# A change to a kernel

A Trainium2 kernel in Tile. Each change is traced through the code before it is run; then its result is given, and at the end why.

## The inputs

From the reference program:

~~~python
D_MODEL = 1024
BATCH = 1
SEQ = 512
DEPTH = 1
GRID_W = 64
CTX_LEN = 256
N_HEADS = 4
D_KEY = D_MODEL // 2
D_VAL = D_MODEL
HEAD_K = D_KEY // N_HEADS
HEAD_V = D_VAL // N_HEADS
DECAY_RANK = 16
DECAY_TAU = 16.0
CHUNK = 64
D_CONV = D_MODEL
CONV_W = 3
D_FF = ((-(-8 * D_MODEL // 3)) + 255) // 256 * 256
EPS = 1e-6
IN_SPLITS = (D_KEY, D_KEY, D_VAL, D_VAL, 2 * DECAY_RANK, D_CONV, D_CONV, D_CONV, D_MODEL, D_MODEL)
N_IN = sum(IN_SPLITS)
kernel_name = "hybrid_gla_shortconv_dit_block"
_drawn_inputs = setup_inputs
def setup_inputs(seed: int = 0) -> dict:
    key = jax.random.key(seed)
    ks = jax.random.split(key, 20)
    nrm = lambda k, shape, s: jax.random.normal(k, shape, jnp.float32) * s
    return {
        "x": nrm(ks[0], (BATCH, SEQ, D_MODEL), 1.0),
        "c": nrm(ks[1], (BATCH, D_MODEL), 1.0),
        "ctx": nrm(ks[2], (BATCH, CTX_LEN, D_MODEL), 1.0),
        "c_ctx": nrm(ks[3], (D_MODEL,), 1.0),
        "w_ada": nrm(ks[4], (DEPTH, D_MODEL, 6 * D_MODEL), 0.5 * D_MODEL ** -0.5),
        "b_ada": nrm(ks[5], (DEPTH, 6 * D_MODEL), 0.01),
        "g_mix": 1.0 + nrm(ks[6], (DEPTH, D_MODEL), 0.02),
        "w_in": nrm(ks[7], (DEPTH, D_MODEL, N_IN), D_MODEL ** -0.5),
        "w_dec_up": nrm(ks[8], (DEPTH, 2, DECAY_RANK, D_KEY), DECAY_RANK ** -0.5),
        "b_dec": nrm(ks[9], (DEPTH, 2, D_KEY), 0.1),
        "g_head": 1.0 + nrm(ks[10], (DEPTH, HEAD_V), 0.02),
        "w_gla_out": nrm(ks[11], (DEPTH, D_VAL, D_MODEL), D_VAL ** -0.5),
        "w_conv": nrm(ks[12], (DEPTH, CONV_W, D_CONV), CONV_W ** -0.5),
        "w_conv_out": nrm(ks[13], (DEPTH, D_CONV, D_MODEL), D_CONV ** -0.5),
        "w_mix_out": nrm(ks[14], (DEPTH, D_MODEL, D_MODEL), D_MODEL ** -0.5),
        "g_ffn": 1.0 + nrm(ks[15], (DEPTH, D_MODEL), 0.02),
        "w_ffn_in": nrm(ks[16], (DEPTH, D_MODEL, 2 * D_FF), D_MODEL ** -0.5),
        "w_ffn_out": nrm(ks[17], (DEPTH, D_FF, D_MODEL), D_FF ** -0.5),
        "g_final": 1.0 + nrm(ks[18], (D_MODEL,), 0.02),
    }
def setup_inputs(seed=0):
    import zlib
    import numpy as np
    out = dict(_drawn_inputs(seed))
    spreads = {}
    factors = {'ctx': 14.554,
     'c_ctx': 22.611,
     'b_ada': 4.45,
     'g_mix': 6.622,
     'w_dec_up': 3.214,
     'b_dec': 64.0,
     'g_head': 176.717,
     'g_ffn': 64.0,
     'g_final': 23.818}
    for name, (base, spread) in spreads.items():
        noise = np.random.default_rng([zlib.crc32(name.encode()), seed]).standard_normal(out[name].shape)
        drawn = base * np.exp(spread * noise) if base else spread * noise
        out[name] = __import__('jax').numpy.asarray(drawn.astype(out[name].dtype))
    for name, factor in factors.items():
        out[name] = (out[name] * factor).astype(out[name].dtype)
    return out
~~~

## The kernel

This version passes the check below. Parts that the changes do not touch are left out, as marked.

~~~python
from contextlib import ExitStack
import concourse.bass as bass
import concourse.tile as tile
from concourse import mybir
from concourse._compat import with_exitstack
from concourse.masks import make_identity
F32 = mybir.dt.float32
F32R = mybir.dt.float32r
BF16 = mybir.dt.bfloat16
U8 = mybir.dt.uint8
AF = mybir.ActivationFunctionType
ALU = mybir.AluOpType
PSUM = bass.MemoryType.PSUM
P = 128
D = 1024
KT = D // P
T = 512
TC = 256
NT = T // P
NC_ = TC // P
H = 4
HV = 256
CH = 64
DFF = 2816
FT = DFF // P
EPS = 1e-6
INV_TAU = 1.0 / 16.0
QSCALE = 128.0 ** -0.5
ORDER0 = "17 B 3 B 4 B 6 B 9 B 1 F0 5 B 1 kt0 1 A 4 F1 kv0 4 kt1 1 A 1 A 2 kv1 3 A 3 o 8 A 13 ot"
ORDER = "10 B 1 B 2 B 6 B 9 B 4 B F0 17 kt0 F1 A 2 kv0 2 kt1 11 kv1 A A 1 A A 2 o 33 ot"
ORDER3 = "3 B 4 B 3 B 12 B 4 B B 9 F1 F0 11 kt0 5 kv0 2 kt1 11 kv1 13 o 10 ot"
CQ, CK, CV, CG, CD = 0, 512, 1024, 2048, 3072
CCB, CCC, CCH, CGA, CGB = 3104, 4128, 5152, 6176, 7200
R_GM, R_GF, R_BA, R_GH, R_BD, R_WC, R_N = 0, 8, 16, 64, 66, 74, 98
@with_exitstack
def hybrid_block(ctx: ExitStack, tc: tile.TileContext, x, c, ctxt, c_ctx, w_ada, b_ada, g_mix, w_in,
                 w_dec_up, b_dec, g_head, w_gla_out, w_conv, w_conv_out, w_mix_out, g_ffn,
                 w_ffn_in, w_ffn_out, g_final, out):
    nc = tc.nc
# ... lines 40 to 42 left out
    cst = ctx.enter_context(tc.tile_pool(name="cst", bufs=1))
    wp = ctx.enter_context(tc.tile_pool(name="wp", bufs=3))
    up = ctx.enter_context(tc.tile_pool(name="up", bufs=1))
    sm = ctx.enter_context(tc.tile_pool(name="sm", bufs=4))
    ps = ctx.enter_context(tc.tile_pool(name="ps", bufs=8, space=PSUM))
    NU = 10
    NX = 29
    G3 = 4
    def u2(name, dt=F32, shape=(P, 512)):
        return up.tile(list(shape), dt, tag="u2", name=name, bufs=NU)
    def uv(name, dt=F32, shape=(P, 512)):
        return up.tile(list(shape), dt, tag="uv", name=name, bufs=6)
    def hbig(name):
        t = [up.tile([P, 4, T], F32R, tag="hb", name=f"{name}{i}", bufs=4) for i in range(4)]
        return t[:2], t[2:]
    def uh(name, dt=F32, shape=(P, 512)):
        return up.tile(list(shape), dt, tag="uh", name=name, bufs=8)
    def uo(name, dt=F32, shape=(P, 512)):
        return up.tile(list(shape), dt, tag="uo", name=name, bufs=8)
    def ux(name, dt=F32, shape=(P, 512)):
        return ep.tile(list(shape), dt, tag="ux", name=name, bufs=NX)
    def bank(name, shape=(P, 512)):
        return ps.tile(list(shape), F32, tag="ps", name=name, bufs=3)
    def gbank(name, shape=(P, 512)):
        return ps.tile(list(shape), F32, tag="pg", name=name, bufs=5)
    pinned = [False]
    def pin(ins):
        if pinned[0]:
            tc.keep_in_program_order(ins)
    class Pinned:
        def __init__(self, engine):
            self.engine = engine
        def __getattr__(self, op):
            return lambda *a, **k: pin(getattr(self.engine, op)(*a, **k))
    act_, dve = Pinned(nc.scalar), Pinned(nc.vector)
    def f32(ap):
        return ap.bitcast(F32)
    def split(src, hi, lo):
        act_.copy(hi, src)
        dve.tensor_sub(lo, src, f32(hi))
    def raw_unit(src, name):
        a, b = src.shape[0] // P, src.shape[1]
        r = wp.tile([P, a, b], F32, tag="raw", name=f"r_{name}", bufs=4)
        nc.sync.dma_start(r, src.rearrange("(a p) b -> p a b", p=P))
        return r
    def split_raw(r, name):
        shp = list(r.shape)
        hi = wp.tile(shp, F32R, tag="whi", name=f"h_{name}", bufs=4)
        lo = wp.tile(shp, F32R, tag="wlo", name=f"l_{name}", bufs=4)
        split(r, hi, lo)
        return hi, lo
    class Slab:
        def __init__(self, w, c0, n, name, k0=0, k1=KT):
            per = 1024 // n
            self.u = []
            for k in range(k0, k1, per):
                e = min(k + per, k1)
                hl = split_raw(raw_unit(w[k * P:e * P, c0:c0 + n], f"{name}_{k}"), f"{name}_{k}")
                self.u += [(hl, i) for i in range(e - k)]
            self.k0 = k0
        def at(self, k, cs):
            (hi, lo), i = self.u[k - self.k0]
            return hi[:, i, cs], lo[:, i, cs]
    def pe_pin(ins):
        if pinned[0]:
            tc.keep_in_program_order(ins)
    def mm(*a, **k):
        pe_pin(nc.tensor.matmul(*a, **k))
    def tr(*a):
        pe_pin(nc.tensor.transpose(*a))
    def mm3(o, a, b, start, stop):
        mm(o, a[0], b[0], start=start, stop=False)
        mm(o, a[0], b[1], start=False, stop=False)
        mm(o, a[1], b[0], start=False, stop=stop)
    def rstd_of(ss, n, width, name):
        r = sm.tile([P, n], F32, tag=f"rs{n}", name=f"rs_{name}")
        act_.activation(r, ss, AF.Sqrt, bias=eps, scale=1.0 / width)
        dve.reciprocal(r, r)
        return r
    c_rows = cst.tile([16, P], F32, name="c_rows")
    nc.sync.dma_start(c_rows[0:8, :], c.rearrange("o (r f) -> (o r) f", f=P))
    nc.sync.dma_start(c_rows[8:16, :], c_ctx.rearrange("(r f) -> r f", f=P))
    ident = cst.tile([P, P], F32, name="ident")
    make_identity(nc, ident)
    vrow = u2("vrow")
    vec = cst.tile([P, R_N], F32, name="vec")
    def small_vectors():
        for r0, src in ((R_GM, g_mix), (R_GF, g_ffn), (R_BA, b_ada), (R_GH, g_head)):
            n = src.shape[1] // P
            nc.sync.dma_start(vrow[r0:r0 + n, :P], src.rearrange("o (r f) -> (o r) f", f=P))
        nc.sync.dma_start(vrow[R_BD:R_BD + 8, :P], b_dec[0].rearrange("d (r f) -> (d r) f", f=P))
        nc.sync.dma_start(vrow[R_WC:R_WC + 24, :P], w_conv[0].rearrange("d (r f) -> (d r) f", f=P))
    eps = cst.tile([P, 1], F32, name="eps")
    nc.vector.memset(eps, EPS)
    ones = cst.tile([P, P], F32R, name="ones")
    smask = cst.tile([P, TC + T], BF16, name="smask")
    nc.vector.memset(smask, 1.0)
    nc.vector.memset(smask.rearrange("p (n c) -> p n c", c=CH)[:, :, 0:1], 0.0)
    zeros = cst.tile([P, T], BF16, name="zeros")
    nc.vector.memset(zeros, 0.0)
    masks = []
    for d in range(2):
        m = u2(f"m{d}")
        if d == 0:
            nc.vector.memset(m[:, P:2 * P], 1.0)
            nc.vector.tensor_copy(ones, m[:, P:2 * P])
        s = 1 if d == 0 else -1
        nc.gpsimd.memset(m, 1.0)
        nc.gpsimd.affine_select(out=m[:, :P], in_=m[:, :P], compare_op=ALU.is_ge, fill=0.0, base=0,
                                pattern=[[s, P]], channel_multiplier=-s)
        mk = cst.tile([P, NT, P], U8, name=f"mask{d}")
        for s_ in range(NT):
            nc.vector.tensor_copy(mk[:, s_, :], m[:, :P])
        masks.append(mk)
    TP = []
    for d in range(2):
        t = cst.tile([P, NT, P], F32, name=f"TP{d}")
        nc.vector.memset(t, 0.0)
        TP.append(t)
    cps = bank("cps")
    nc.tensor.transpose(cps[:, :16], c_rows, ident[:16, :16])
    c2 = cst.tile([P, 16], F32, name="c2")
    nc.scalar.activation(c2, cps[:, :16], AF.Silu)
    root = sm.tile([P, 1], F32, tag="ss", name="root")
    nc.scalar.activation(root, c2[:, 0:1], AF.Sqrt, bias=eps, scale=0.0)
    c2v = c2.rearrange("p (s k) -> p k s", s=2)
    hp = tc.alloc_tile_pool(name="hp", bufs=1)
    cw = u2("cw", F32, (P, KT, 32))
    nc.vector.memset(cw, 0.0)
    nc.vector.tensor_copy(cw[:, :, 0:2], c2v)
    sel = hp.tile([P, 2, 2], F32, name="sel")
    for s_ in range(2):
        nc.vector.tensor_add(sel[:, s_, :], ident[:, 32 * s_:32 * s_ + 2], ident[:, 64 + 32 * s_:66 + 32 * s_])
    xsT = hp.tile([P, KT, T], F32, name="xsT")
    def token_load(i):
        if i < NT:
            xt = hp.tile([P, D], F32, tag="xt", name=f"xt{i}", bufs=4)
            nc.sync.dma_start(xt, x[i * P:(i + 1) * P, :])
        else:
            xt = wp.tile([P, D], F32, tag="raw", name=f"xt{i}", bufs=4)
            nc.sync.dma_start(xt, ctxt[(i - NT) * P:(i - NT + 1) * P, :])
        return xt
    def normed(i, xt):
        junk = u2(f"junk{i}", BF16, (P, D))
        ss = sm.tile([P, 1], F32, tag="ss", name=f"ss{i}")
        act_.activation(junk, xt, AF.Square, accum_out=ss)
        dve.tensor_scalar_mul(xt, xt, rstd_of(ss, 1, D, f"x{i}"))
    def turn(i, xt, dst, j):
        for hh_ in range(2):
            tp = gbank(f"xtp{i}_{hh_}", (P, 4, P))
            for k in range(4):
                tr(tp[:, k, :], xt[:, (hh_ * 4 + k) * P:(hh_ * 4 + k + 1) * P], ident)
            (act_.copy if hh_ == 0 else dve.tensor_copy)(dst[hh_][:, :, j * P:(j + 1) * P], tp)
    modT = cst.tile([P, KT, 2, 2], F32, name="modT")
    gs = cst.tile([P, KT, 2], F32, name="gs")
    def ada_load(hf):
        us = []
        for k in range(KT):
            src = w_ada[k * P:(k + 1) * P, :2 * D].rearrange("p (s f) -> p s f", s=2)[:, :, hf * 512:(hf + 1) * 512]
            if hf == 0:
                ts = [(uo if s_ else uh)(f"wa{k}{s_}") for s_ in range(2)]
                for s_ in range(2):
                    nc.sync.dma_start(ts[s_], src[:, s_, :])
            else:
                if k % 2 == 0:
                    t = wp.tile([P, 2, 512], F32, tag="raw", name=f"wa1{k}", bufs=4)
                else:
                    t = hp.tile([P, 2, 512], F32, tag="wa", name=f"wa1{k}", bufs=4)
                nc.sync.dma_start(t, src)
                ts = [t[:, s_, :] for s_ in range(2)]
            us.append(ts)
        return us
    def ada_rows(hf, us):
        rows = gbank(f"ada{hf}")
        for k in range(KT):
            for s_ in range(2):
                g_ = 64 * (k % 2) + 32 * s_
                mm(rows[g_:g_ + 32, :], cw[:, k, :], us[k][s_], start=k < 2, stop=k >= KT - 2)
        rsb = u2(f"adar{hf}")
        dve.tensor_copy(rsb, rows)
        return rsb
    hhi, hlo = hbig("h")
    h = [(hhi[k // 4][:, k % 4, :], hlo[k // 4][:, k % 4, :]) for k in range(KT)]
    hc = []
    def mod_split(src, f, j, hi, lo):
        g_, sh = gs[:, f, j:j + 1], modT[:, f, 0, j:j + 1]
        act_.activation(hi, src, AF.Identity, scale=g_, bias=sh)
        dve.tensor_scalar(src, src, g_, sh, ALU.mult, ALU.add)
        dve.tensor_sub(lo, src, f32(hi))
    def mod_cols(hf, rsb):
        cp = gbank(f"adac{hf}")
        for i in range(4):
            mm(cp[:, 4 * i:4 * i + 4], rsb[:, i * P:(i + 1) * P], sel.rearrange("p s c -> p (s c)"), start=True, stop=True)
        fs = slice(4 * hf, 4 * hf + 4)
        ba = vec[:, R_BA:R_BA + 2 * KT].rearrange("p (s f) -> p f s", s=2)
        dve.tensor_tensor(modT[:, fs], cp[:, 0:16].rearrange("p (f s c) -> p f s c", f=4, s=2),
                          ba[:, fs, :].unsqueeze(3).broadcast_to([P, 4, 2, 2]), ALU.add)
        dve.scalar_tensor_tensor(gs[:, fs, :], modT[:, fs, 1, :], 1.0,
                                 vec[:, R_GM + 4 * hf:R_GM + 4 * hf + 4].unsqueeze(2).broadcast_to([P, 4, 2]), ALU.add, ALU.mult)
    def modulate(f):
        mod_split(xsT[:, f, :], f, 0, *h[f])
    def wdu_load():
        wraw = u2("wraw")
        whi_ = u2("wdhi", F32R)
        for d in range(2):
            for r in range(4):
                nc.sync.dma_start(wraw[d * 64 + r * 16:d * 64 + r * 16 + 16, :], w_dec_up[0, d])
        return wraw, whi_
    def wdu_split(wraw, whi_):
        dve.tensor_copy(whi_, wraw)
        for d in range(2):
            a = d * 64
            dve.tensor_copy(wdu[a:a + 32, :], f32(whi_)[a:a + 32, :])
            dve.tensor_sub(wdu[a + 32:a + 64, :], wraw[a + 32:a + 64, :], f32(whi_)[a + 32:a + 64, :])
    wdu = cst.tile([P, 512], F32R, name="wdu")
    ddT = cst.tile([P, TC + T], F32R, name="ddT")
    def proj(slab, j, name, rhs=None, lo=0, n=T, o=None):
        o = bank(name) if o is None else o
        for _ in proj_steps(slab, j, o, rhs, lo, n):
            pass
        return o
    def proj_steps(slab, j, o, rhs=None, lo=0, n=T):
        rhs = rhs or h
        for k in range(KT):
            if k:
                yield
            mm3(o[:, lo:lo + n], slab.at(k, slice(j * P, (j + 1) * P)),
                (rhs[k][0][:, lo:lo + n], rhs[k][1][:, lo:lo + n]), k == 0, k == KT - 1)
    def run(steps):
        for _ in steps:
            pass
    pr = [dict(v=[None] * (NC_ + NT)) for _ in range(H)]
    stv = [u2(f"st{i}", F32, (P, 4, P)) for i in range(2)]
    def v_load(hd, q):
        return raw_unit(w_in[q * 512:(q + 1) * 512, CV + hd * HV:CV + (hd + 1) * HV], f"v{hd}_{q}")
    def v_split(hd, q, r):
        hi, lo = split_raw(r, f"v{hd}_{q}")
        pr[hd].setdefault("vw", []).extend((hi[:, i, :], lo[:, i, :]) for i in range(4))
    def kq_load(hd, q):
        t = wp.tile([P, 4, 256], F32, tag="raw", name=f"r_kq{hd}_{q}", bufs=4)
        nc.sync.dma_start(t[:, :, 0:P], w_in[q * 512:(q + 1) * 512, CK + hd * P:CK + (hd + 1) * P].rearrange("(a p) b -> p a b", p=P))
        nc.sync.dma_start(t[:, :, P:], w_in[q * 512:(q + 1) * 512, CQ + hd * P:CQ + (hd + 1) * P].rearrange("(a p) b -> p a b", p=P))
        return t
    def slab_split(store, key, q, r, name):
        if key not in store:
            store[key] = Slab.__new__(Slab)
            store[key].u, store[key].k0 = [], 0
        hl = split_raw(r, name)
        store[key].u += [(hl, i) for i in range(4)]
    def kq_split(hd, q, r):
        slab_split(pr[hd], "kq", q, r, f"kq{hd}_{q}")
    def v_tile(hd, i):
        units = pr[hd]["vw"]
        o = bank(f"v{hd}_{i}")
        for k in range(KT):
            yield
            a = hc[k] if i < NC_ else h[k]
            j = (i if i < NC_ else i - NC_) * P
            mm3(o[:, :HV], (a[0][:, j:j + P], a[1][:, j:j + P]), units[k], k == 0, k == KT - 1)
        v_done(hd, i, o)
    def v_done(hd, i, o):
        if i % 2 == 0:
            pr[hd]["vt", i // 2] = uv(f"v{hd}_{i // 2}", F32R, (P, 2, HV)), u2(f"vl{hd}_{i // 2}", F32R, (P, 2, HV))
        t = tuple(w_[:, i % 2, :] for w_ in pr[hd]["vt", i // 2])
        split(o[:, :HV], *t)
        pr[hd]["v"][i] = t
        if hd == 0:
            st = stv[i // 4][:, i % 4, :].rearrange("p (d m l r) -> p d m l r", d=2, m=2, l=2)
            ddr = o[:, HV:HV + 32].rearrange("p (d r) -> p d r", d=2)
            ddh = sm.tile([P, 2, 16], F32R, tag="ddh", name=f"ddh{i}", bufs=2)
            act_.copy(ddh, ddr)
            act_.copy(st[:, :, :, 0, :], f32(ddh).unsqueeze(2).broadcast_to([P, 2, 2, 16]))
            dve.tensor_tensor(st[:, :, :, 1, :], ddr.unsqueeze(2).broadcast_to([P, 2, 2, 16]),
                              f32(ddh).unsqueeze(2).broadcast_to([P, 2, 2, 16]), ALU.subtract)
    def k_tile(hd, ctx_):
        if "kT" not in pr[hd]:
            pr[hd]["kT"] = gp.tile([P, TC + T], F32, tag="kT", name=f"kT{hd}", bufs=2)
        kT = pr[hd]["kT"]
        if ctx_:
            o = bank(f"kc{hd}")
            yield
            yield from proj_steps(pr[hd]["kq"], 0, o, hc, 0, TC)
            act_.copy(kT[:, :TC], o[:, :TC])
        else:
            o = bank(f"kl{hd}")
            yield
            yield from proj_steps(pr[hd]["kq"], 0, o)
            act_.copy(kT[:, TC:], o)
    def q_tile(hd):
        o = bank(f"q{hd}")
        yield
        yield from proj_steps(pr[hd]["kq"], 1, o)
        pr[hd]["qT"] = gp.tile([P, T], F32, tag="qT", name=f"qT{hd}", bufs=2)
        dve.tensor_scalar_mul(pr[hd]["qT"], o, QSCALE)
    def ddt(a, e):
        tp = gbank(f"ddt{a}")
        for i in range(a, e):
            tr(tp[:, (i - a) * P:(i - a + 1) * P], stv[i // 4][:, i % 4, :], ident)
        dve.tensor_copy(ddT[:, a * P:e * P], tp[:, :(e - a) * P])
    NW = HV + 32
    def w0_load(p_):
        r = hp.tile([P, 2, NW + 256], F32, tag="wr", name=f"r_w0{p_}", bufs=3)
        for d0, c0, n in ((0, CV, HV), (HV, CD, 32), (NW, CK, P), (NW + P, CQ, P)):
            nc.sync.dma_start(r[:, :, d0:d0 + n], w_in[p_ * 256:(p_ + 1) * 256, c0:c0 + n].rearrange("(a p) b -> p a b", p=P))
        return r
    def w0_at(k, a, e):
        return tuple(w_[:, k % 2, a:e] for w_ in w0[k // 2])
    def gather_v(os, src, k):
        for i, o in enumerate(os):
            mm3(o[:, :NW], tuple(w_[:, i * P:(i + 1) * P] for w_ in src[k]), w0_at(k, 0, NW), k == 0, k == KT - 1)
    def gather(o, c0, src, k, n=T):
        mm3(o[:, :n], w0_at(k, c0, c0 + P), tuple(w_[:, :n] for w_ in src[k]), k == 0, k == KT - 1)
    w0 = []
    def warm(n):
        for _ in range(n):
            mm(vo[0], zeros[:, :P], zeros, start=True, stop=True)
    vo = [bank(f"v0_{NC_}")]
    was = [ada_load(0)]
    xts = [token_load(i) for i in range(NT)]
    small_vectors()
    wrs = [w0_load(p_) for p_ in range(2)]
    was.append(ada_load(1))
    wrs += [w0_load(p_) for p_ in range(2, 4)]
    wdu_ = wdu_load()
    lat = (xsT[:, :4, :], xsT[:, 4:, :])
    pinned[0] = True
    rsb = ada_rows(0, was[0])
    normed(0, xts[0])
    vps = bank("vps")
    tr(vps[:, :R_N], vrow[:R_N, :P], ident[:R_N, :R_N])
    dve.tensor_copy(vec, vps[:, :R_N])
    mod_cols(0, rsb)
    for i in range(NT):
        if i + 1 < NT:
            normed(i + 1, xts[i + 1])
        warm(3)
        turn(i, xts[i], lat, i)
    warm(6)
    def w0_split(p_):
        w0.append(split_raw(wrs[p_], f"w0{p_}"))
    modulate(0)
    w0_split(0)
    for f in range(1, 4):
        modulate(f)
    w0_split(1)
    wdu_split(*wdu_)
    vo += [(bank if i < 3 else gbank)(f"v0_{NC_ + i}") for i in range(1, NT)]
    ko, qo = gbank("kl0"), gbank("q0")
    def mod_ctx(f):
        t = uh(f"hc{f}", F32R, (P, 2, TC))
        mod_split(xcT[f // 4][:, f % 4, :], f, 1, t[:, 0, :], t[:, 1, :])
        hc.append((t[:, 0, :], t[:, 1, :]))
    def gather_kq(k):
        gather(ko, NW, h, k)
        gather(qo, NW + P, h, k)
    for k in range(KT):
        if k == 3:
            rsb = ada_rows(1, was[1])
        gather_v(vo, h, k)
        if k == 3:
            mod_cols(1, rsb)
            modulate(4)
            w0_split(2)
            modulate(5)
            modulate(6)
            w0_split(3)
            modulate(7)
            xts = [token_load(NT + i) for i in range(NC_)]
            for i in range(NC_):
                normed(NT + i, xts[i])
        gather_kq(k)
        if k == 5:
            xcT = [wp.tile([P, 4, TC], F32, tag="raw", name=f"xcT{i}", bufs=4) for i in range(2)]
            for i in range(NC_):
                turn(NT + i, xts[i], xcT, i)
            for f in range(KT):
                mod_ctx(f)
    hp.release()
    gp = tc.alloc_tile_pool(name="gp", bufs=1)
    og = []
    kT0 = pr[0]["kT"] = gp.tile([P, TC + T], F32, tag="kT", name="kT0", bufs=2)
    act_.copy(kT0[:, TC:], ko)
    pr[0]["qT"] = gp.tile([P, T], F32, tag="qT", name="qT0", bufs=2)
    dve.tensor_scalar_mul(pr[0]["qT"], qo, QSCALE)
    vc = [gbank(f"v0_{i}") for i in range(NC_)]
    kc = gbank("kc0")
    for i in range(NT):
        v_done(0, NC_ + i, vo[i])
    for k in range(KT + 2):
        if k < KT:
            gather_v(vc, hc, k)
        if k >= 2:
            gather(kc, NW, hc, k - 2, TC)
    def head0_ctx():
        for i in range(NC_):
            v_done(0, i, vc[i])
        act_.copy(kT0[:, :TC], kc[:, :TC])
    def g3(name, bufs):
        return gp.tile([P, TC + T], F32, tag="g3", name=name, bufs=bufs)
    NCH, NLC, NS = (TC + T) // CH, T // CH, (TC + T) // P
    orders = [list(range(NS)), [1, 0] + list(range(NS - 1, NC_ - 1, -1))]
    def decays(hd):
        t1s, las, bs = [], [], []
        for d in range(2):
            bd = vec[:, R_BD + d * H + hd:R_BD + d * H + hd + 1]
            t1, la = g3(f"t1_{hd}{d}", G3), g3(f"la_{hd}{d}", G3)
            for (o0, n_) in ((0, TC), (TC, T)):
                z = gbank(f"z{hd}{d}{o0}")
                mm(z[:, :n_], wdu[d * 64:(d + 1) * 64, hd * P:(hd + 1) * P], ddT[d * 64:(d + 1) * 64, o0:o0 + n_],
                                 start=True, stop=True)
                act_.activation(t1[:, o0:o0 + n_], z[:, :n_], AF.Abs, bias=bd)
                dve.tensor_scalar(la[:, o0:o0 + n_], z[:, :n_], bd, 0.0, ALU.add, ALU.min)
            t1s.append(t1)
            las.append(la)
            yield
        for d in range(2):
            act_.activation(t1s[d], t1s[d], AF.Exp, scale=-1.0)
        yield
        for d in range(2):
            act_.activation(t1s[d], t1s[d], AF.Ln, bias=1.0)
            dve.tensor_sub(las[d], t1s[d], las[d])
            b = g3(f"b_{hd}{d}", G3)
            if d == 0:
                dve.tensor_tensor_scan(b, smask, las[d], 0.0, ALU.mult, ALU.add)
            else:
                dve.tensor_tensor_scan(b[:, ::-1], smask, las[d][:, ::-1], 0.0, ALU.mult, ALU.add)
            bs.append(b)
            if d == 0:
                yield
        pr[hd]["b"] = bs
    def scaled(hd):
        kT, qT = pr[hd]["kT"], pr[hd]["qT"]
        pr[hd].update(parts=[], k2s=[None, None], q2s=[None, None], decs=[None, None], kts=[None, None], states=[{}, {}])
        def first(d):
            bc = pr[hd]["b"][d].rearrange("p (n c) -> p n c", c=CH)
            mid, last = (CH // 2 - 1, CH - 1) if d == 0 else (CH // 2, 0)
            lat = bc[:, TC // CH:, :]
            X1 = gp.tile([P, NLC, CH], F32, tag="g2", name=f"X1_{hd}{d}", bufs=6)
            dve.tensor_tensor(X1, lat, lat[:, :, mid:mid + 1].broadcast_to([P, NLC, CH]), ALU.subtract)
            k2 = g3(f"k2_{hd}{d}", G3)
            dve.tensor_tensor(k2.rearrange("p (n c) -> p n c", c=CH), bc, bc[:, :, last:last + 1].broadcast_to([P, NCH, CH]), ALU.subtract)
            return bc[:, :, last], X1.rearrange("p n c -> p (n c)"), k2
        def exps1(d, X1):
            q1 = gp.tile([P, T], F32, tag="g2", name=f"q1_{hd}{d}", bufs=6)
            k1 = gp.tile([P, T], F32, tag="g2", name=f"k1_{hd}{d}", bufs=6)
            act_.activation(q1, X1, AF.Exp, scale=-INV_TAU)
            act_.activation(k1, X1, AF.Exp, scale=INV_TAU)
            return q1, k1
        def exps2(d, ends, k2):
            q2 = gp.tile([P, T], F32, tag="g2", name=f"q2_{hd}{d}", bufs=6)
            act_.activation(q2, pr[hd]["b"][d][:, TC:], AF.Exp, scale=-INV_TAU)
            act_.activation(k2, k2, AF.Exp, scale=INV_TAU)
            ed = sm.tile([P, NCH], F32, tag="ed", name=f"ed{hd}{d}")
            act_.activation(ed, ends, AF.Exp, scale=-INV_TAU)
            return q2, ed
        e0, X0, k20 = first(0)
        q10, k10 = exps1(0, X0)
        yield
        e1, X1, k21 = first(1)
        q20, ed0 = exps2(0, e0, k20)
        yield
        dve.tensor_mul(q10, q10, qT)
        dve.tensor_mul(k10, k10, kT[:, TC:])
        q11, k11 = exps1(1, X1)
        yield
        dve.tensor_mul(q20, q20, qT)
        dve.tensor_mul(k20, k20, kT)
        pr[hd]["parts"].append((q10, k10, q20, k20, ed0, 0, 1))
        q21, ed1 = exps2(1, e1, k21)
        yield
        dve.tensor_mul(q11, q11, qT)
        dve.tensor_mul(k11, k11, kT[:, TC:])
        yield
        dve.tensor_mul(q21, q21, qT)
        dve.tensor_mul(k21, k21, kT)
        pr[hd]["parts"].append((q11, k11, q21, k21, ed1, 1, 0))
    def scores(hd, d):
        q1, k1, q2, k2, ed, first_half, second_half = pr[hd]["parts"][d]
        F = gbank(f"F{hd}{d}", (P, NT, P))
        mm(F.rearrange("p s c -> p (s c)"), zeros[:, :P], zeros, start=True, stop=True)
        HC = CH // 2
        for s_ in range(NT):
            for c_ in range(2):
                for hf in range(2):
                    ko = c_ * CH + hf * HC
                    q0, q1_ = (c_ * CH, (c_ + 1) * CH) if hf == first_half else (ko, ko + HC)
                    mm(F[ko:ko + HC, s_, q0:q1_], k1[:, s_ * P + ko:s_ * P + ko + HC],
                                     q1[:, s_ * P + q0:s_ * P + q1_], start=True, stop=True)
            ko, qo = first_half * CH, second_half * CH
            mm(F[ko:ko + CH, s_, qo:qo + CH], k2[:, TC + s_ * P + ko:TC + s_ * P + ko + CH],
                             q2[:, s_ * P + qo:s_ * P + qo + CH], start=True, stop=True)
        dve.copy_predicated(TP[d], masks[d], F)
# ... lines 535 to 537 left out
        dve.tensor_tensor(q2p[:, :, second_half, :], q2p[:, :, second_half, :],
                                ed2[:, NC_:, first_half:first_half + 1].broadcast_to([P, NT, CH]), ALU.mult)
        dve.tensor_tensor(k2p[:, :, first_half, :], k2p[:, :, first_half, :],
                                ed2[:, :, second_half:second_half + 1].broadcast_to([P, NS, CH]), ALU.mult)
        dec = sm.tile([P, NS], F32, tag="dec", name=f"dec{hd}{d}")
# ... lines 543 to 546 left out
    def keys(hd, d):
        kt = gp.tile([P, NS - 1, P], F32R, tag="kt", name=f"kt{hd}{d}", bufs=2)
        parts = []
        for a, e in ((0, 2), (2, NS - 1)):
            tp = gbank(f"kt{hd}{d}{a}", (P, 4, P))
            for i in range(a, e):
                s_ = orders[d][i]
                tr(tp[:, i - a, :], pr[hd]["k2s"][d][:, s_ * P:(s_ + 1) * P], ident)
            kl = u2(f"ktl{hd}{d}{a}", F32R, (P, e - a, P))
            split(tp[:, :e - a, :], kt[:, a:e, :], kl)
            parts += [(kt[:, a + i, :], kl[:, i, :]) for i in range(e - a)]
        pr[hd]["kts"][d] = parts
    def recur(hd, d):
        v, kts, decs, states = (pr[hd][n] for n in ("v", "kts", "decs", "states"))
        S = None
        if d == 1:
            pf = gp.tile([P, T], F32, tag="g2", name=f"pf{hd}", bufs=6)
            dve.tensor_add(pf, TP[0].rearrange("p s c -> p (s c)"), TP[1].rearrange("p s c -> p (s c)"))
            pr[hd]["pf"] = [gp.tile([P, T], F32R, tag="g2", name=f"pf{i}{hd}", bufs=6) for i in "hl"]
            split(pf, *pr[hd]["pf"])
        kv = [gbank(f"kv{hd}{d}{i}", (P, 2, HV)) for i in range(3)]
        for i, s_ in enumerate(orders[d][:-1]):
            mm3(kv[i // 2][:, i % 2, :], kts[d][i], v[s_], True, True)
        for i, s_ in enumerate(orders[d][:-1]):
            Sn = gp.tile([P, HV], F32, tag="S", name=f"S{hd}{d}{s_}", bufs=9)
# ... lines 572 to 575 left out
            S = Sn
            states[d][orders[d][i + 1]] = S
    def outputs(hd):
        v, q2s, states = (pr[hd][n] for n in ("v", "q2s", "states"))
        pf = pr[hd]["pf"]
        ss = sm.tile([P, NT], F32, tag="sso", name=f"sso{hd}")
        ops = []
        for s_ in range(NT):
            sl = slice(s_ * P, (s_ + 1) * P)
            if s_ % 2 == 0:
                ob = gbank(f"o{hd}{s_}", (P, 2, HV))
            o = ob[:, s_ % 2, :]
            mm3(o, tuple(w_[:, sl] for w_ in pf), v[NC_ + s_], True, False)
            for d in range(2):
                mm(o, q2s[d][:, sl], states[d][NC_ + s_], start=False, stop=d == 1)
            ops.append(o)
        for s_ in range(NT):
            junk = gp.tile([P, HV], F32, tag="junk", name=f"ju{hd}{s_}")
            act_.activation(junk, ops[s_], AF.Square, accum_out=ss[:, s_:s_ + 1])
        pr[hd]["o"] = ops, rstd_of(ss, NT, HV, f"o{hd}")
    def turned(hd):
        ops, r = pr[hd]["o"]
        ot = [gbank(f"ot{hd}{j}") for j in range(2)]
        for s_ in range(NT):
            on = gp.tile([P, HV], F32, tag="on", name=f"on{hd}{s_}", bufs=2)
            act_.mul(on, ops[s_], r[:, s_:s_ + 1])
            for j in range(2):
                tr(ot[j][:, s_ * P:(s_ + 1) * P], on[:, j * P:(j + 1) * P], ident)
        for j in range(2):
            t = uo(f"og{hd}{j}")
            dve.tensor_scalar_mul(t, ot[j], vec[:, R_GH + j:R_GH + j + 1])
            og.append(t)
    mg = [None] * KT
    slabs = {}
    def g_tile(hd, j):
        o = bank(f"g{hd}_{j}")
        yield
        yield from proj_steps(slabs["g", hd], j, o)
        t = gp.tile([P, T], F32, tag="sg", name=f"sg{hd}_{j}", bufs=3)
# ... lines 615 to 620 left out
            dve.tensor_mul(og[i], og[i], t_)
        g_open.clear()
        act_.activation(t, o, AF.Silu)
        dve.tensor_mul(og[2 * hd + j], og[2 * hd + j], t)
    g_open = []
    def gb_tile(p_, j):
        o = bank(f"gb{p_}{j}")
        yield
        yield from proj_steps(slabs["gb", p_], j, o)
        mg[2 * p_ + j] = uh(f"m{p_}{j}")
        act_.activation(mg[2 * p_ + j], o, AF.Sigmoid)
    G_ORDER = [("g", 1), ("g", 2), ("gb", 0), ("gb", 1), ("gb", 2), ("g", 3), ("gb", 3)]
    queue = [("g", 0, q) for q in range(2)] + [(a, n_, q) for n_ in range(1, H) for a in ("v", "kq") for q in range(2)] + [(a, n_, q) for a, n_ in G_ORDER for q in range(2)]
    loaded = []
    def load_unit():
        if len(loaded) < len(queue):
            a, n_, q = queue[len(loaded)]
            if a == "v":
                r = v_load(n_, q)
            elif a == "kq":
                r = kq_load(n_, q)
            else:
                c0 = (CG if a == "g" else CGB) + n_ * 256
                r = raw_unit(w_in[q * 512:(q + 1) * 512, c0:c0 + 256], f"{a}{n_}_{q}")
            loaded.append(r)
    splits = [0]
    def split_unit():
        i = splits[0]
        splits[0] += 1
        a, n_, q = queue[i]
        if a == "v":
            v_split(n_, q, loaded[i])
        elif a == "kq":
            kq_split(n_, q, loaded[i])
        else:
            slab_split(slabs, (a, n_), q, loaded[i], f"{a}{n_}_{q}")
        load_unit()
    def fills(hd):
        if hd < 0:
            for j in range(2):
                yield from g_tile(0, j)
        elif hd + 1 < H:
            n_ = hd + 1
            for i in range(NC_ + NT):
                yield from v_tile(n_, i)
            for t in (k_tile(n_, True), k_tile(n_, False), q_tile(n_)):
                yield from t
        else:
            for a, p_ in G_ORDER:
                for j in range(2):
                    yield from (g_tile if a == "g" else gb_tile)(p_, j)
    for _ in range(4):
        load_unit()
    stages = {hd: dict(A=decays(hd), B=scaled(hd)) for hd in range(H)}
    split_unit()
    head0_ctx()
    split_unit()
    ddt(NC_, NC_ + NT)
    SPLITS0 = (3, 7)
    SPLITS = (3, 34, 60, 61)
    SPLITS1 = (25, 34, 60, 61)
    SPLITS3 = (8, 15, 24, 29, 42, 46, 48, 58, 71, 76, 79, 96)
    work, nwork = fills(-1), 0
    def fill(n, hd):
        nonlocal nwork
        for _ in range(n):
            if nwork in (SPLITS0 if hd < 0 else SPLITS1 if hd == 0 else SPLITS if hd + 1 < H else SPLITS3):
                split_unit()
            next(work, None)
            nwork += 1
    fill(4, -1)
    ddt(0, NC_)
    for _ in range(2):
        next(stages[0]["A"])
    fill(5, -1)
    next(stages[0]["A"])
    fill(8, -1)
    run(stages[0]["A"])
    for hd in range(H):
        work, nwork = fills(hd), 0
        for p_ in ((ORDER0 if hd == 0 else ORDER) if hd + 1 < H else ORDER3).split():
            if p_ == "A":
                if hd + 1 < H:
                    next(stages[hd + 1]["A"], None)
            elif p_ == "B":
                next(stages[hd]["B"], None)
            elif p_ in ("ot", "o"):
                (turned if p_ == "ot" else outputs)(hd)
            elif p_[0] in "Fk":
                dict(F=scores, kt=keys, kv=recur)[p_[:-1]](hd, int(p_[-1]))
            else:
                fill(int(p_), hd)
        if hd + 1 < H:
            run(stages[hd + 1]["A"])
            fill(73 - nwork, hd)
    fill(113 - nwork, H - 1)
    pinned[0] = False
    gp.release()
    ep = ctx.enter_context(tc.tile_pool(name="ep", bufs=1))
    mod2 = cst.tile([P, KT], F32, name="mod2")
    gates = {}
    ada_todo = [(2, q) for q in range(4)] + [(3, q) for q in range(4)] + [(4, q) for q in range(4)] + [(5, q) for q in range(4)]
    ada_open = []
    def ada_tick():
        for m, q, acc in ada_open:
            o = gbank(f"ad{m}{q}")
            if m != 3:
                for i in range(2):
                    nc.tensor.matmul(o[:, :256], ones, acc[:, i, :], start=i == 0, stop=i == 1)
                g_ = gates[m][q // 2][:, (q % 2) * 256:(q % 2 + 1) * 256]
                nc.vector.tensor_add(g_, g_, o[:, :256])
            else:
# ... lines 733 to 735 left out
                nc.vector.tensor_tensor(mod2[:, c_:c_ + 2], o[:, 0:4].rearrange("p (f s) -> p f s", s=2)[:, :, 0],
                                        vec[:, R_BA + 24 + c_:R_BA + 24 + c_ + 2], ALU.add)
        ada_open.clear()
        if not ada_todo:
            return
        m, q = ada_todo.pop(0)
        if m != 3 and q == 0:
            gates[m] = [u2(f"gt{m}{i}") for i in range(2)]
            for i in range(2):
                nc.sync.dma_start(gates[m][i], b_ada[0, m * D + i * 512:m * D + (i + 1) * 512].partition_broadcast(P))
        acc = u2(f"acc{m}{q}", F32, (P, 256))
        for z in range(2):
            c0 = m * D + q * 256
            w_ = raw_unit(w_ada[z * 512:(z + 1) * 512, c0:c0 + 256], f"wa{m}{q}_{z}")
            for k in range(4):
                ck = c2[:, z * 4 + k:z * 4 + k + 1]
# ... lines 752 to 760 left out
    ROWS, GW = T // CH, 64
    cu = []
    for pr in range(KT // 2):
# ... lines 764 to 774 left out
        for j in range(2):
# ... lines 776 to 779 left out
            uc = ux(f"uc{ct}", F32, (P, ROWS, GW))
            w_ = [vec[:, R_WC + i * KT + ct:R_WC + i * KT + ct + 1] for i in range(3)]
            nc.vector.tensor_scalar_mul(uc, t, w_[1])
            nc.vector.scalar_tensor_tensor(uc[:, :, 1:], t[:, :, :GW - 1], w_[0], uc[:, :, 1:], ALU.mult, ALU.add)
# ... lines 784 to 795 left out
    def branch_gate(pr):
        sl_ = Slab(w_in, CGA + pr * 256, 256, f"ga{pr}")
        for j in range(2):
            o = proj(sl_, j, f"ga{pr}{j}")
            sas[pr, j] = ux(f"sa{pr}{j}")
            nc.scalar.activation(sas[pr, j], o, AF.Sigmoid)
# ... lines 802 to 829 left out
    for i in range(2):
        gf = uo(f"gf{i}")
        nc.sync.dma_start(gf, g_ffn[0, i * 512:(i + 1) * 512].partition_broadcast(P))
        nc.vector.scalar_tensor_tensor(gates[4][i], gates[4][i], 1.0, gf, ALU.add, ALU.mult)
    x1 = []
    for t in range(NT):
        xt = [uo(f"x1_{t}{i}") for i in range(2)]
        for i in range(2):
            nc.sync.dma_start(xt[i], x[t * P:(t + 1) * P, i * 512:(i + 1) * 512])
        x1.append(xt)
    sso = cst.tile([P, NT, 2], F32, name="ssm")
# ... lines 841 to 843 left out
    def scale2(t):
        ss = sm.tile([P, 1], F32, tag="ss", name=f"s2_{t}")
        dve.tensor_add(ss, sso[:, t, 0:1], sso[:, t, 1:2])
        r = rstd_of(ss, 1, D, f"f{t}")
        return lambda: gained2(t, r)
    def gained2(t, r):
        for q in range(2):
            xgs[t, q] = u2(f"xg{t}{q}")
            dve.scalar_tensor_tensor(xgs[t, q], x1[t][q], r, gates[4][q], ALU.mult, ALU.mult)
    tps = {}
    def turn2(t):
        for q in range(2):
            tp = tps[t, q] = (gbank if t < 2 else bank)(f"x1t{t}{q}", (P, 4, P))
            for k in range(4):
                tr(tp[:, k, :], xgs[t, q][:, k * P:(k + 1) * P], ident)
    def add2(t, q):
        tmp = tps[t, q, 0] = u2(f"h2t{t}{q}", F32, (P, 4, P))
        dve.tensor_tensor(tmp, tps[t, q], mod2[:, 4 * q:4 * q + 4].unsqueeze(2).broadcast_to([P, 4, P]), ALU.add)
    def split2(t, q):
        split(tps[t, q, 0], h2h[q][:, :, t * P:(t + 1) * P], h2l[q][:, :, t * P:(t + 1) * P])
    def shift2(t):
        for q in range(2):
            tmp = tps[t, q, 0] = u2(f"h2t{t}{q}", F32, (P, 4, P))
            for k in range(4):
                act_.activation(tmp[:, k, :], tps[t, q][:, k, :], AF.Identity, bias=mod2[:, 4 * q + k:4 * q + k + 1])
            split2(t, q)
    def residual(t, ch, o):
        tmp = u2(f"mt{ch}{t}")
        dve.tensor_mul(tmp, o, gates[2][ch])
        dve.tensor_add(x1[t][ch], x1[t][ch], tmp)
        act_.activation(tmp, x1[t][ch], AF.Square, accum_out=sso[:, t, ch:ch + 1])
    def mix(t, ch, sl_, after=None):
        o = bank(f"mx{ch}{t}")
        for k in range(KT):
            mm3(o, tuple(a[:, t * P:(t + 1) * P] for a in me[k]), sl_.at(k, slice(0, 512)), k == 0, k == KT - 1)
            if after and k in after:
                after[k]()
        return o
# ... lines 882 to 891 left out
    def ff_split(a, q):
        slab_split(ff0, a, q, raws[a, q], f"{a}0_{q * 4}")
# ... lines 894 to 896 left out
        def a1():
            add2(1, 0)
            ff_split("fa", 0)
            split2(1, 0)
        def a3():
            add2(1, 1)
            ff_split("fa", 1)
            split2(1, 1)
        def a5():
            gains[2]()
            ff_split("fb", 0)
# ... lines 908 to 923 left out
    for pr in range(FT // 2):
        if pr == 0:
            todo = [(ff0["fa"], 0), (ff0["fa"], 1), (ff0["fb"], 0), (ff0["fb"], 1)]
            obs = [gbank(f"f{pr}{i}") for i in range(4)]
            for c0 in (0, 256):
                for i, ((sl_, j), o) in enumerate(zip(todo, obs)):
# ... lines 930 to 948 left out
    for i in range(2):
        nc.sync.dma_start(gfb[i], g_final[i * 512:(i + 1) * 512].partition_broadcast(P))
    sso = cst.tile([P, NT, 3], F32, name="ssf")
    KL = 14
    for ch in range(2):
        sl_ = Slab(w_ffn_out, ch * 512, 512, f"fo{ch}", 0, FT)
        obs = [[((gbank if (t + ch) % 2 else bank)(f"fo{ch}{t}"), 0, 512, 0)] for t in range(NT - ch)]
        if ch == 1:
            obs.append([(mk(f"fo{ch}l{i}"), i * 256, (i + 1) * 256, i) for i, mk in enumerate((bank, gbank))])
        steps = [(k, t, p_) for k in range(KL) for t in range(NT) for p_ in obs[t]]
        steps += [(k, t, p_) for t in range(NT) for p_ in obs[t] for k in range(KL, FT)]
        for k, t, (o, a, e, _) in steps:
            mm3(o[:, :e - a], tuple(w_[:, t * P:(t + 1) * P] for w_ in act[k]), sl_.at(k, slice(a, e)), k == 0, k == FT - 1)
        for t in range(NT):
# ... lines 963 to 970 left out
            else:
                ss = sm.tile([P, 1], F32, tag="ss", name=f"sf{t}")
# ... lines 973 to 978 left out
                for i in range(2):
                    nc.sync.dma_start(out[t * P:(t + 1) * P, i * 512:(i + 1) * 512], x1[t][i])
_INS = ["x", "c", "ctx", "c_ctx", "w_ada", "b_ada", "g_mix", "w_in", "w_dec_up", "b_dec", "g_head", "w_gla_out",
        "w_conv", "w_conv_out", "w_mix_out", "g_ffn", "w_ffn_in", "w_ffn_out", "g_final"]
_OUTS = [((1, 512, 1024), "float32")]
def kernel(**inputs):
# ... lines 985 to 991 left out
    for name in _INS:
        a = _np.ascontiguousarray(inputs[name])
        arrays[f"in_{name}_dram"] = a
        args.append(nc.dram_tensor(f"in_{name}_dram", a.shape, _mybir.dt.from_np(a.dtype), kind="ExternalInput").ap())
    for i, (shape, dtype) in enumerate(_OUTS):
        dt = _mybir.dt.from_np(_np.dtype(dtype))
        args.append(nc.dram_tensor(f"out_{i}_dram", shape, dt, kind="ExternalOutput").ap())
# ... lines 999 to 1003 left out
~~~

## The check

Each version is built for the chip and then run in the instruction-level simulator with its race detector on. The run must end, and the outputs must be finite and agree with the reference within bounds. A version can fail by a data race, a semaphore race, a deadlock, NaN or inf, wrong values, a read of memory that it has not written, or a refusal by the build. The simulator fills memory that was never written with NaN and refuses most reads of bytes that still belong to an earlier tile. Tile gives a tile its slot at its first write; tiles of one tag take their slots in the order in which the code first writes them, while other ready work may be reordered; a deadlock over slots is found when the kernel is built. The race detector takes semaphore waits and drains, with what follows from them, as order. Queue order serves between TensorE's matmuls and transposes, except in the row-tile case below; on another engine it does not order a compute instruction's write after an earlier compute instruction's read, whatever the distance. It also counts as data races, when nothing orders them, two engines on one PSUM bank and 32-partition quadrant, reads included; two matmuls from different row tiles of one tiling mode into one bank and quadrant; and two Pool instructions in which different Q7 cores both read or both write the same 16 partitions, the cores being counted from each operand's start partition. A wait on an engine's compute instruction covers its earlier compute instructions. Most reads of SBUF or PSUM bytes last written under another tensor's name are refused, padding included.

## Change 1, to the kernel above

~~~diff
--- before.py
+++ after.py
@@ -126,12 +126,12 @@
     make_identity(nc, ident)
     vrow = u2("vrow")
     vec = cst.tile([P, R_N], F32, name="vec")
-    def small_vectors():
-        for r0, src in ((R_GM, g_mix), (R_GF, g_ffn), (R_BA, b_ada), (R_GH, g_head)):
+    def small_vectors(vs):
+        for r0, src in vs:
             n = src.shape[1] // P
-            nc.sync.dma_start(vrow[r0:r0 + n, :P], src.rearrange("o (r f) -> (o r) f", f=P))
-        nc.sync.dma_start(vrow[R_BD:R_BD + 8, :P], b_dec[0].rearrange("d (r f) -> (d r) f", f=P))
-        nc.sync.dma_start(vrow[R_WC:R_WC + 24, :P], w_conv[0].rearrange("d (r f) -> (d r) f", f=P))
+            for d in range(src.shape[0]):
+                nc.sync.dma_start(vrow[r0 + d * n:r0 + (d + 1) * n, :P], src[d:d + 1, :].rearrange("o (r f) -> (o r) f", f=P))
+    small_vectors(((R_GM, g_mix), (R_BA, b_ada)))
     eps = cst.tile([P, 1], F32, name="eps")
     nc.vector.memset(eps, EPS)
     ones = cst.tile([P, P], F32R, name="ones")
@@ -199,15 +199,15 @@
         us = []
         for k in range(KT):
             src = w_ada[k * P:(k + 1) * P, :2 * D].rearrange("p (s f) -> p s f", s=2)[:, :, hf * 512:(hf + 1) * 512]
-            if hf == 0:
+            if hf == 1:
                 ts = [(uo if s_ else uh)(f"wa{k}{s_}") for s_ in range(2)]
                 for s_ in range(2):
                     nc.sync.dma_start(ts[s_], src[:, s_, :])
             else:
                 if k % 2 == 0:
-                    t = wp.tile([P, 2, 512], F32, tag="raw", name=f"wa1{k}", bufs=4)
+                    t = wp.tile([P, 2, 512], F32, tag="raw", name=f"wa0{k}", bufs=4)
                 else:
-                    t = hp.tile([P, 2, 512], F32, tag="wa", name=f"wa1{k}", bufs=4)
+                    t = hp.tile([P, 2, 512], F32, tag="wa", name=f"wa0{k}", bufs=4)
                 nc.sync.dma_start(t, src)
                 ts = [t[:, s_, :] for s_ in range(2)]
             us.append(ts)
@@ -357,27 +357,27 @@
         for _ in range(n):
             mm(vo[0], zeros[:, :P], zeros, start=True, stop=True)
     vo = [bank(f"v0_{NC_}")]
+    xts = [token_load(i) for i in range(NT)]
     was = [ada_load(0)]
-    xts = [token_load(i) for i in range(NT)]
-    small_vectors()
     wrs = [w0_load(p_) for p_ in range(2)]
     was.append(ada_load(1))
     wrs += [w0_load(p_) for p_ in range(2, 4)]
+    small_vectors(((R_GF, g_ffn), (R_GH, g_head), (R_BD, b_dec[0]), (R_WC, w_conv[0])))
+    xcs = [token_load(NT + i) for i in range(NC_)]
     wdu_ = wdu_load()
     lat = (xsT[:, :4, :], xsT[:, 4:, :])
     pinned[0] = True
-    rsb = ada_rows(0, was[0])
+    vps = bank("vps")
+    tr(vps[:, :64], vrow[:64, :P], ident[:64, :64])
+    dve.tensor_copy(vec[:, :64], vps[:, :64])
     normed(0, xts[0])
-    vps = bank("vps")
-    tr(vps[:, :R_N], vrow[:R_N, :P], ident[:R_N, :R_N])
-    dve.tensor_copy(vec, vps[:, :R_N])
-    mod_cols(0, rsb)
     for i in range(NT):
         if i + 1 < NT:
             normed(i + 1, xts[i + 1])
-        warm(3)
         turn(i, xts[i], lat, i)
-    warm(6)
+    rsb = ada_rows(0, was[0])
+    mod_cols(0, rsb)
+    warm(9)
     def w0_split(p_):
         w0.append(split_raw(wrs[p_], f"w0{p_}"))
     modulate(0)
@@ -385,7 +385,6 @@
     for f in range(1, 4):
         modulate(f)
     w0_split(1)
-    wdu_split(*wdu_)
     vo += [(bank if i < 3 else gbank)(f"v0_{NC_ + i}") for i in range(1, NT)]
     ko, qo = gbank("kl0"), gbank("q0")
     def mod_ctx(f):
@@ -407,14 +406,13 @@
             modulate(6)
             w0_split(3)
             modulate(7)
-            xts = [token_load(NT + i) for i in range(NC_)]
             for i in range(NC_):
-                normed(NT + i, xts[i])
+                normed(NT + i, xcs[i])
         gather_kq(k)
         if k == 5:
             xcT = [wp.tile([P, 4, TC], F32, tag="raw", name=f"xcT{i}", bufs=4) for i in range(2)]
             for i in range(NC_):
-                turn(NT + i, xts[i], xcT, i)
+                turn(NT + i, xcs[i], xcT, i)
             for f in range(KT):
                 mod_ctx(f)
     hp.release()
@@ -428,11 +426,17 @@
     kc = gbank("kc0")
     for i in range(NT):
         v_done(0, NC_ + i, vo[i])
-    for k in range(KT + 2):
-        if k < KT:
-            gather_v(vc, hc, k)
-        if k >= 2:
-            gather(kc, NW, hc, k - 2, TC)
+    def head0_gather():
+        for k in range(KT + 2):
+            if k < KT:
+                gather_v(vc, hc, k)
+            if k >= 2:
+                gather(kc, NW, hc, k - 2, TC)
+            if k == 5:
+                ddt(NC_, NC_ + NT)
+                wdu_split(*wdu_)
+                tr(vps[:, 64:R_N], vrow[64:R_N, :P], ident[64:R_N, 64:R_N])
+                dve.tensor_copy(vec[:, 64:], vps[:, 64:R_N])
     def head0_ctx():
         for i in range(NC_):
             v_done(0, i, vc[i])
@@ -672,10 +676,10 @@
     for _ in range(4):
         load_unit()
     stages = {hd: dict(A=decays(hd), B=scaled(hd)) for hd in range(H)}
+    head0_gather()
+    split_unit()
     split_unit()
     head0_ctx()
-    split_unit()
-    ddt(NC_, NC_ + NT)
     SPLITS0 = (3, 7)
     SPLITS = (3, 34, 60, 61)
     SPLITS1 = (25, 34, 60, 61)
~~~

### Trace

1. The diff, hunk by hunk.
 - `small_vectors(vs)` loops over pairs and rows. The `g_mix` and `b_ada` loads of `vrow` are issued early.
 - `ada_load`: half 0 now uses tags "raw" (4 slots) and "wa" (4). Half 1 uses "uh" and "uo" (8 each).
 - Load order: tokens, ada 0, two `w0` units, ada 1, two `w0` units, the remaining vectors, the context tokens `xcs` (tag "raw"), then `wdu`.
 - `vps` is transposed first, for rows 0 to 63 only. `ada_rows(0)` and `mod_cols(0)` move after the turns, and `warm(9)` replaces the earlier warms.
 - `wdu_split` leaves the early part.
 - `xts` becomes `xcs` for the context tokens.
 - The context gather becomes `head0_gather()`. At k == 5 it adds `ddt`, `wdu_split`, a second transpose into `vps[:, 64:R_N]` and the copy to `vec[:, 64:]`.
 - The calls around `head0_ctx` are reordered.

2. `small_vectors` shapes. `b_dec[0]` is (2, 512), so n = 4 and rows are 66–69 and 70–73. `w_conv[0]` is (3, 1024), so n = 8 and rows are 74 to 97. `g_head` has n = 2, rows 64–65. `b_ada` has n = 48, rows 16–63. `g_ffn` covers 8–15. Rows 0 to 97 are all written, in the old places.

3. Does the first transpose read unwritten rows? `vrow[:64, :P]` covers R_GM, R_GF and R_BA. All three have a DMA earlier in the code, so Tile records the dependency. `mod_cols` reads `vec` columns 16–31 and 0–7, within `vec[:, :64]`. The initialisation question closes there.

4. Is the second transpose a legal operand set? `vrow[64:98]` and `ident[64:98, 64:98]` both start at partition 64, a legal row-tile start. The output is [128, 34] float32 in one bank. The identity block is a diagonal block, so it is still an identity. It begins a bank already evacuated by `dve.tensor_copy(vec[:, :64], ...)`, so clearing bits there loses nothing. Legal.

5. "raw" slots. The first four tiles are `wa0` for k = 0, 2, 4, 6. `xcs` 0 and 1 take slots released by `ada_rows(0)`, then `xcT` 0 and 1 follow. `xcs` are read by `turn` at k == 5 and released; four slots suffice. Half 1 in "uh"/"uo" is read by `ada_rows(1)` at k == 3, before `mod_ctx` at k == 5 writes the eight `hc` tiles. No cycle there.

6. Could the DMA order be a cycle? `w0_load(3)` needs a fourth "wr" slot of three, so it follows `w0_split(0)`. The R_GF load is written after it, and the first `vps` transpose needs R_GF; its `vec` copy is pinned on Vector ahead of `w0_split(0)`. With loads kept in code order on the sync queue, that would be circular. The loads are not pinned, however, and ready work may be reordered, so the R_GF load can pass the blocked one. This remains a possible fault, not a certain one.

7. Now the "ps" tag: `bank` has `bufs=3`. List its tiles in order of first write:
 - `cps`: written by the Silu transpose, finished once `c2` is made.
 - `vps`: `tr(vps[:, :64], ...)`, now the first pinned PE instruction.
 - `vo[0]`: first written by `warm(9)`, since `vo[0]` gets no write at its `bank()` call.
 - `vo[1]` and `vo[2]`: from `(bank if i < 3 else gbank)` with i = 1, 2. `vo[3]` is a `gbank`.

8. Before the change, `vps` had its last access at the whole `dve.tensor_copy(vec, vps[:, :R_N])`, before the gathers. So `cps`'s and `vps`'s slots served `vo[1]` and `vo[2]`. After it, the same tile object `vps` is also written and read in `head0_gather` at k == 5. Its release follows all its accessors, so the slot is held until `dve.tensor_copy(vec[:, 64:], vps[:, 64:R_N])`.

9. Run the slots by hand.
 - `cps` takes slot 0 and releases it.
 - `vps` takes slot 1 and holds it.
 - `vo[0]` takes slot 2 (or the released 0).
 - `vo[1]` takes the last free one.
 - `vo[2]` is first written by `gather_v(vo, h, 0)`, i = 2, and finds `vps`, `vo[0]` and `vo[1]` in all three.

10. Can any of the three be freed first? `vo[0]` and `vo[1]` accumulate over k = 0 to 7 and are read by `v_done(0, NC_ + i, vo[i])`, after the loop. Their k = 1 matmuls come after `vo[2]`'s k = 0 matmuls on the PE. `vps` is freed only by the later `tr(vps[:, 64:R_N], ...)` and its copy.

11. Could the scheduler hoist that transpose ahead? Its inputs are ready early: `vrow` and `ident`. But `pinned[0] = True` is set before the first `vps` transpose and is cleared only after the head loop. Both `mm` and `tr` go through `pe_pin`, which calls `tc.keep_in_program_order(ins)`. So the second transpose stays behind every gather matmul, including those of `vo[2]`. Hoisting is closed off.

12. The cycle: `vo[2]`'s first matmul needs a "ps" slot; the slot needs the second `vps` transpose; that transpose is ordered after `vo[2]`'s matmuls. The five "pg" banks cannot help, since tags have separate slots, and 3 + 5 already fill the eight PSUM banks.

13. Remaining places. `wdu` is written at k == 5 of `head0_gather`, before `decays(0)` reads it; `vec[:, 64:]` likewise precedes its uses as `bd` and R_GH. `ddt(NC_, ...)` reads `stv` after the latent `v_done` calls. The "u2" tag has ten slots; late `wraw`, `whi_`, `vrow`, two `st` and the `vl` tiles stay below that. No earlier fault appears.

14. Weighing: the "ps" cycle of steps 9 to 12 holds on every schedule and ranks above the possible load-order cycle of step 6. Four live banks are asked of three slots, with pinned PE order closing the way out. The forecast is a slot deadlock found at the build.

Verdict before the run: it deadlocks (chance of passing: 3 in 100).

### Result

The version deadlocked.

~~~text
DeadlockException: Deadlock detected!
Tile v0_4_371 (needed by I-381, InstMatmult from kernel.py::110) is waiting for a slot of tag 'ps' of pool 'ps' (bufs=3); all of that tag's slots are held by v0_2_138, v0_3_370, vps_236.
If the tiles on a line above must be live at the same time, raise bufs= for their tag or give some of them another tag.
  line 1003, in kernel: with _tile.TileContext(nc) as tc:
~~~

## Trying a fix

Steps 7 to 12 found this fault: `v0_4_371` is `vo[2]`, stopped at I-381, while `v0_2_138`, `v0_3_370` and `vps_236` hold all three "ps" slots. The late rows need a separate bank, taken after the latent `v_done` calls.

~~~diff
--- before.py
+++ after.py
@@ -436,6 +436,7 @@
                 ddt(NC_, NC_ + NT)
                 wdu_split(*wdu_)
-                tr(vps[:, 64:R_N], vrow[64:R_N, :P], ident[64:R_N, 64:R_N])
-                dve.tensor_copy(vec[:, 64:], vps[:, 64:R_N])
+                vps2 = bank("vps2")
+                tr(vps2[:, 64:R_N], vrow[64:R_N, :P], ident[64:R_N, 64:R_N])
+                dve.tensor_copy(vec[:, 64:], vps2[:, 64:R_N])
     def head0_ctx():
         for i in range(NC_):
~~~

`vps` now ends at its first copy, so its slot can serve `vo[2]`. `vps2` is first written after the latent `v_done` calls have released `vo[0]` to `vo[2]`, and only its own columns are read. The load-order doubt of step 6 looks settled: `v0_3_370` already held a slot, which needs the first `w0` split to have been scheduled. What remains is a hidden fault later, in the "u2" slots or the transpose starting at partition 64; both counts look sound. Chance of passing: 85 in 100.

The patched version passed the check.

The run confirms that a separate late bank removes the slot cycle, and that no second fault lay behind it for the check; the patched version was not run on a chip. The patch cures the fault and keeps the whole change, the late transpose included. By count, `gbank` would also fit: two `vc`, `kc`, the `ddt` bank and `vps2` make five for `bufs=5`.

## Why change 1 failed

The rule comes from the message and the code: tag "ps" has `bufs=3` in `bank`, and a tile keeps its slot until its last access. Before the change that last access was `dve.tensor_copy(vec, vps[:, :R_N])`, ahead of the latent gather, so one copy of all `R_N` columns ended the tile before `vo[1]` and `vo[2]` asked for their slots. The change gives `vps` a second use in `head0_gather`, which pinned order keeps behind the matmuls of `vo[2]`, while `vo[2]` needs a slot before those matmuls can be placed.

On a chip. The build stops while the instructions are being ordered, so no program exists and nothing reaches a chip.

The trace in hindsight. Steps 7 to 12 decided the case: they named the holders and the waiter, and step 11 used `pe_pin` to rule out an early second transpose. Step 11's "every gather matmul" is too wide: it holds for the latent gather, but the context gather's matmuls for `k` from 6 on come after that transpose. The cycle needs only the latent ones.

Step 6's doubt rested on an assumption about the order of the loads. The patched version keeps the same load order and `wr` with `bufs=3`, and it builds and passes, so that doubt is settled as no fault. It also keeps the transpose from partition 64, so the run bears out step 4's operand set.

To carry over. When a change gives an existing tile a later second use, extend its life to that use, recount the live tiles of its tag at every first write in between, and check whether pinned order keeps the later use from moving ahead.
